# A change to a kernel

A Trainium2 kernel in Tile for eight cores. Each change is traced through the code before it is run; then its result is given, and at the end why.

## The inputs

From the reference program:

~~~python
D_MODEL = 1024
BATCH = 1
SEQ = 256
DEPTH = 2
GRID_W = 64
CTX_LEN = 256
N_EVEN = (DEPTH + 1) // 2
N_ODD = DEPTH // 2
N_MOD = 9
DEEPNORM_ALPHA = (2.0 * DEPTH) ** 0.25
DEEPNORM_BETA = (8.0 * DEPTH) ** -0.25
LN_EPS = 1e-5
RMS_EPS = 1e-6
MACARON_WEIGHT = 0.5
FFN_HIDDEN = ((8 * D_MODEL // 3 + 255) // 256) * 256
HYENA_WIDTH = D_MODEL // 2
HYENA_ORDER = 2
HYENA_FILTERS = HYENA_ORDER - 1
HYENA_PROJ = (HYENA_ORDER + 1) * HYENA_WIDTH
HYENA_BANDS = 16
HYENA_EMB = 1 + 2 * HYENA_BANDS
HYENA_FILTER_HIDDEN = 64
HYENA_FAST_DECAY = 0.3
HYENA_SLOW_DECAY = 1.5
HYENA_TARGET = 1e-2
GLA_WIDTH = D_MODEL - HYENA_WIDTH
GLA_HEADS = 4
GLA_DV = GLA_WIDTH // GLA_HEADS
GLA_DK = GLA_DV // 2
GLA_QK = GLA_HEADS * GLA_DK
GLA_RANK = 16
GLA_TAU = 16.0
GLA_CHUNK = 64
EVEN_SIZES = (HYENA_PROJ, GLA_QK, GLA_QK, GLA_WIDTH, GLA_WIDTH, GLA_RANK, GLA_RANK)
EVEN_IN = HYENA_PROJ + 2 * GLA_QK + 2 * GLA_WIDTH + 2 * GLA_RANK
ATTN_HEAD_DIM = 128
ATTN_KV_HEADS = 2
~~~

The reference program's inputs, by name, type and shape, before any split over the cores:

~~~text
x: bfloat16 [1, 256, 1024]
c: bfloat16 [1, 1024]
ctx: bfloat16 [1, 256, 1024]
c_ctx: bfloat16 [1024]
ada_w: bfloat16 [2, 1024, 9216]
ada_b: bfloat16 [2, 9216]
ln_g: bfloat16 [2, 3, 1024]
ln_b: bfloat16 [2, 3, 1024]
ffn_w1: bfloat16 [2, 2, 1024, 5632]
ffn_w2: bfloat16 [2, 2, 2816, 1024]
even_w_in: bfloat16 [1, 1024, 3104]
even_w_out: bfloat16 [1, 1024, 1024]
hyena_conv_w: bfloat16 [1, 3, 1536]
hyena_conv_b: bfloat16 [1, 1536]
hyena_f_w1: bfloat16 [1, 33, 64]
hyena_f_b1: bfloat16 [1, 64]
hyena_f_fr1: bfloat16 [1, 64]
hyena_f_w2: bfloat16 [1, 64, 64]
hyena_f_b2: bfloat16 [1, 64]
hyena_f_fr2: bfloat16 [1, 64]
hyena_f_w3: bfloat16 [1, 64, 1024]
hyena_f_b3: bfloat16 [1, 1024]
hyena_skip: bfloat16 [1, 1, 512]
gla_gate_up: bfloat16 [1, 2, 16, 256]
gla_gate_b: bfloat16 [1, 2, 256]
gla_norm_g: bfloat16 [1, 128]
attn_w_in: bfloat16 [1, 1024, 1536]
attn_w_out: bfloat16 [1, 1024, 1024]
attn_q_norm: bfloat16 [1, 128]
attn_k_norm: bfloat16 [1, 128]
~~~

## The kernel

This version passes the check below. Parts that the changes do not touch are left out, as marked.

~~~python
import math
import ml_dtypes
import numpy as np
import concourse.bass as bass
from concourse import mybir
ACT = mybir.ActivationFunctionType
ALU = mybir.AluOpType
AX = mybir.AxisListType
BF = mybir.dt.bfloat16
F32 = mybir.dt.float32
I32 = mybir.dt.int32
U16 = mybir.dt.uint16
G8 = [list(range(8))]
ALPHA = (2.0 * 2) ** 0.25
LN_EPS = 1e-5
RMS_EPS = 1e-6
FF = 2816
HF = 352
SZ = (128, 128, 96)
TWO_PI = 2.0 * math.pi
MAGIC = 12582912.0
RSQRT_SEED = float(0x5F3759DF)
def input_shard_spec():
    c8 = ("core_a", "core_b", "hbm")
    return {
        "ffn_w2": (None, None, c8, None),
        "attn_w_out": (None, c8, None),
    }
def _consts():
    f = np.float32
    L = 256
# ... lines 32 to 52 left out
    sb = (tp < tk).astype(f)
# ... lines 54 to 58 left out
    col = np.tile(np.arange(64, dtype=f), 4)
# ... lines 60 to 81 left out
def kernel(tc, ins, outs):
    nc = tc.nc
    out = outs[0]
    C = {k: nc.inline_tensor(v, name="kc_" + k) for k, v in _consts().items()}
# ... lines 86 to 90 left out
    V, S, P, T = nc.vector, nc.scalar, nc.gpsimd, nc.tensor
    from contextlib import ExitStack
    with ExitStack() as es:
# ... lines 94 to 100 left out
        def sb(name, shape, dt=BF):
            return wp.tile(list(shape), dt, name=name)
        SINGLE = ("osq", "ors", "ln_xc", "ln_rs", "snd", "rcv", "aT", "ac", "h0", "h1", "sn_", "we", "wo", "ga_", "la", "ot", "rp_", "pe", "pn")
        def rt(tag, shape, dt=BF):
            return (r1 if tag.startswith(SINGLE) else rot).tile(list(shape), dt, name=tag)
        def gu():
            return ps_gu.tile([128, 512], F32, name="gu")
        def py():
            return ps_y.tile([128, 512], F32, name="py")
        def pu():
            return ps_u.tile([128, 512], F32, name="pu")
        def pm(dt=F32):
            return ps_m.tile([128, 512 if dt == F32 else 1024], dt, name="pm")
        class Model:
            t = 0.0
            acc = 0.0
            last = None
            trig = None
            mile = None
            a0 = None
        md = Model()
        def after_(inst, other):
            tc.add_manual_dep(
                inst.ins,
                other.ins.name,
                mybir.DependencyInfo(mybir.DependencyClass.Sync, mybir.DependencyReason.DATA),
                reason="pace",
            )
        def keep_warm(n, behind=None):
            p = py()
            for i in range(n):
                x = T.matmul(p[:, 0:256], ident[:, 128:256], ident[:], start=True, stop=True)
                if i == 0 and behind is not None:
                    after_(x, behind)
            md.last = x
            md.t += 0.12 * n
        def mm(out_, lhsT, rhs, start=True, stop=True):
            n = 1
            for d in rhs.shape[1:]:
                n *= d
            md.acc += max(n, 56) * (4.0 if lhsT.dtype == F32 else 1.0) / 2400.0 * 1.2
            md.last = T.matmul(out_, lhsT, rhs, start=start, stop=stop)
        def tp(out_, in_, idn):
            md.acc += 128 / 2400.0 * 1.2
            md.last = T.transpose(out_, in_, idn)
        def after(inst, other):
            tc.add_manual_dep(
                inst.ins,
                other.ins.name,
                mybir.DependencyInfo(mybir.DependencyClass.Sync, mybir.DependencyReason.DATA),
                reason="paced load",
            )
# ... lines 153 to 157 left out
        S.dma_start(out=crow[0:8, :], in_=ins["c"].rearrange("b (k p) -> (b k) p", p=128))
        S.dma_start(out=crow[8:16, :], in_=ins["c_ctx"].rearrange("(k p) -> k p", p=128))
        ident = sb("ident", [128, 256])
        ld(out=ident[:], in_=C["pi"][:, :])
        I = ident[:, 128:256]
        PERM = ident[:, 0:128]
        groups = [(0, 0, 2), (0, 2, 3), (0, 5, 4), (1, 0, 5), (1, 5, 4)]
        ada_sb, adab_sb = {}, {}
        def load_ada(gi):
            l, s0, n = groups[gi]
            w = rt("adaw", [128, 8, n * 128])
            ada_sb[gi] = w
            bt = sb(f"adab{gi}", [1, n * 128])
            adab_sb[gi] = bt
            def piece(k0, kn):
                return lambda: [ld(out=w[:, k0 : k0 + kn, :], in_=ins["ada_w"][l, k0 * 128 : (k0 + kn) * 128, bass.ds(pid * (n * 128) + s0 * 1024, n * 128)].rearrange("(k p) f -> p k f", p=128))]
            def bias():
                return [ld(out=bt[:], in_=ins["ada_b"][l : l + 1, bass.ds(pid * (n * 128) + s0 * 1024, n * 128)])]
            ps = [(0.397 * n, piece(0, 4)), (0.397 * n, piece(4, 4)), (0.05, bias)]
            return ps
        def now(pieces):
            r = []
            for _, f in pieces:
                r += f()
            return r
        now(load_ada(0))
        xin = {}
        for st, nm in ((1, "ctx"), (0, "x")):
# ... lines 186 to 188 left out
        def load_w1(l, j):
            w = rot.tile([128, 8, 704], BF, name="w1")
            W1[l, j] = w
            def piece(h, kh):
                return lambda: [
                    ld(
                        out=w[:, kh * 4 : kh * 4 + 4, h * HF : (h + 1) * HF],
                        in_=ins["ffn_w1"][l, j, kh * 512 : kh * 512 + 512, bass.ds(pid * HF + h * FF, HF)].rearrange("(k p) f -> p k f", p=128),
                    )
                ]
            return [(1.1, piece(h, kh)) for h in range(2) for kh in range(2)]
        def load_w2(l, j):
            w = rot.tile([128, 3, 1024], BF, name="w2")
            W2[l, j] = w
            return [
                (0.8, lambda: [ld(out=w[:, 0, :], in_=ins["ffn_w2"][l, j, 0:128, :])]),
                (0.8, lambda: [ld(out=w[:, 1, :], in_=ins["ffn_w2"][l, j, 128:256, :])]),
                (0.6, lambda: [ld(out=w[0:96, 2, :], in_=ins["ffn_w2"][l, j, 256:352, :])]),
            ]
# ... lines 208 to 222 left out
        dec = sb("dec", [128, 2, 64], F32)
        CS = sb("CS", [128, 2, 512])
        GT = sb("GT", [128, 2, 2, 256])
        we = rt("we", [128, 8, 544])
        HYC, QC, GC, LC, KC, VC = 0, 192, 256, 320, 352, 416
        GUw = sb("GUw", [128, 128])
        P.memset(GUw[:], 0.0)
        GL = sb("GL", [128, 516], F32)
        TF, TB, SF, SB_ = (GL[:, i * 128 : (i + 1) * 128] for i in range(4))
        EXF, EXB = GL[:, 512:514], GL[:, 514:516]
        MK = sb("MK", [128, 256], U16)
        wo = rt("wo", [128, 2, 1024])
        RP = sb("RP", [128, 2, 256])
        def lde(c0, n, expr):
            return lambda: [ld(out=we[:, :, c0 : c0 + n], in_=ins["even_w_in"][0, :, bass.ds(expr, n)].rearrange("(k p) f -> p k f", p=128))]
        def ld_f3(h):
            return lambda: [
                ld(out=fw3[0:64, h * 64 : h * 64 + 64], in_=ins["hyena_f_w3"][0, :, bass.ds(pid * 64 + h * 512, 64)]),
                ld(out=fw3[64:65, h * 64 : h * 64 + 64], in_=ins["hyena_f_b3"][:, bass.ds(pid * 64 + h * 512, 64)]),
            ]
        def ld_gu(b0, d):
            cc = slice(d * 64, d * 64 + 64)
            return lambda: [
                ld(out=GUw[b0 + 16 * d : b0 + 16 * d + 16, cc], in_=ins["gla_gate_up"][0, d, :, bass.ds(head * 64, 64)]),
                ld(out=GUw[b0 + 32 : b0 + 33, cc], in_=ins["gla_gate_b"][0, d : d + 1, bass.ds(head * 64, 64)]),
            ]
        def one(out_, in_):
            return lambda: [ld(out=out_, in_=in_)]
# ... lines 251 to 271 left out
        for st in (0, 1):
# ... lines 273 to 302 left out
        for st in (0, 1):
# ... lines 304 to 306 left out
        for st in (0, 1):
# ... lines 308 to 320 left out
        S.dma_start(out=fT[:], in_=C["featsT"][:, :])
        fw1b, fw2b = sb("fw1b", [33, 64]), sb("fw2b", [64, 64])
        S.dma_start(out=fw1b[:], in_=ins["hyena_f_w1"][0])
        S.dma_start(out=fw2b[:], in_=ins["hyena_f_w2"][0])
# ... lines 325 to 331 left out
        def exch(dst, src, stream, **kw):
            with ExitStack() as sx:
                if md.trig is not None:
                    sx.enter_context(tc.issue_after(md.trig))
                cc = sx.enter_context(tc.collective(replica_groups=G8, shared_outs=[dst], sems=1, stream=stream))
                (r,) = cc.sems
                n = cc.remote_dma_broadcast_einops(dst, src, remote_sem=r, **kw)
                md.trig = [i for i in nc.cur_bb.bb.instructions if "HostgenTrigger" in type(i).__name__][-1]
                cc.wait_inc(r, n, acquire=[dst])
        def allgather(dst, src, stream):
            exch(dst, src, stream, repeat="R p f -> S p R f")
        def alltoall(dst, src, stream):
            exch(dst, src, stream, rearrange="R p S f -> S p R f")
        warmed = sb("warmed", [128, 8, 1], F32)
        allgather(warmed[:], warm[:], "warm")
        MODS = {}
        def ada(gi):
            l, s0, n = groups[gi]
            w, bt = ada_sb[gi], adab_sb[gi]
            p = pm()
            own = sb(f"adao{gi}", [128, n * 2], F32)
            for i in range(n):
                o = p[:, 4 * i : 4 * i + 4]
                mm(o, bt[:, i * 128 : (i + 1) * 128], one2[:], start=True, stop=False)
                for k in range(8):
                    mm(o, w[:, k, i * 128 : (i + 1) * 128], scT[:, k].rearrange("p h s -> p (h s)"), start=False, stop=(k == 7))
            V.tensor_reduce(own[:].rearrange("p (i s) -> p i s", s=2), p[:, 0 : 4 * n].rearrange("p (i h s) -> p i s h", h=2, s=2), axis=AX.X, op=ALU.add)
            full = sb(f"adaf{gi}", [128, 8, n * 2], F32)
            allgather(full[:], own[:], "ada")
            v = full[:].rearrange("p r (i s) -> p (r i) s", s=2)
            for s in range(n):
                MODS[l, s0 + s] = v[:, s * 8 : s * 8 + 8, :]
            return own
# ... lines 365 to 369 left out
        a0, a0p = {}, {}
        for st in (1, 0):
# ... lines 372 to 379 left out
        for st in (1, 0):
# ... lines 381 to 387 left out
        def load_z():
            pz = pu()
            pzb = pz[:].bitcast(BF)[:, 0:512].rearrange("p (d t) -> p d t", d=8)
            for dt in range(8):
                tp(pzb[:, dt, :], xown[:, dt * 128 : (dt + 1) * 128], I[0:64, 0:64])
            for st in (0, 1):
                z[st] = rt(f"z{st}", [128, 8, 32], F32)
                S.copy(z[st][:], pzb[:, :, st * 32 : st * 32 + 32])
# ... lines 396 to 401 left out
        def load_parA():
            pa2 = pm(BF)
            tp(pa2[:, 0:32], rowA[:], I[0:32, 0:32])
            with tc.issue_after(md.a0.ins):
                V.tensor_copy(parA[:], pa2[:, 0:32])
        def load_parB():
            with tc.issue_after(md.a0.ins):
                V.tensor_copy(rowB[96:128, 64:128], rowB[96:128, 0:64])
            pb_ = pm(BF)
            tp(pb_[:, 0:128], rowB[:], I)
            V.tensor_copy(parB[:], pb_[:, 0:128])
        def lng(l, s):
            i = (l * 3 + s) * 8
            return parB[:, i : i + 8], parB[:, 48 + i : 56 + i]
        GATES, NEXT = {}, {}
        def prep_gate(l, s, f, E=V):
            g = sb(f"gate{l}{s}", [128, 8, 2], F32)
            E.tensor_scalar(g[:], MODS[l, 3 * s + 2], f, None, ALU.mult)
            GATES[l, s] = g
        def prep_next(l, s, l2, s2, E=V):
            g, b = lng(l, s)
            gb = g.unsqueeze(2).broadcast_to([128, 8, 2])
            bb = b.unsqueeze(2).broadcast_to([128, 8, 2])
            t = sb(f"nt{l}{s}", [128, 8, 2], F32)
            gp = sb(f"ng{l}{s}", [128, 8, 2], F32)
            bp = sb(f"nb{l}{s}", [128, 8, 2], F32)
            E.tensor_scalar(t[:], MODS[l2, 3 * s2 + 1], 1.0, None, ALU.add)
            E.tensor_tensor(out=gp[:], in0=t[:], in1=gb, op=ALU.mult)
            E.tensor_tensor(out=bp[:], in0=t[:], in1=bb, op=ALU.mult)
            E.tensor_tensor(out=bp[:], in0=bp[:], in1=MODS[l2, 3 * s2], op=ALU.add)
            NEXT[l, s] = (gp, bp)
# ... lines 433 to 438 left out
        def sine(dst, src, b, fr):
            u = rt("la", [64, 256], F32)
            w = rt("ga_a", [64, 256], F32)
            V.tensor_scalar(u[:], src, parA[0:64, b : b + 1], parA[0:64, fr : fr + 1], ALU.add, ALU.mult)
            V.tensor_scalar(w[:], u[:], 1.0 / TWO_PI, MAGIC, ALU.mult, ALU.add)
            V.tensor_scalar(w[:], w[:], -MAGIC, -TWO_PI, ALU.add, ALU.mult)
            V.tensor_tensor(w[:], w[:], u[:], ALU.add)
            V.tensor_scalar(w[:], w[:], math.pi * (1 - 1e-7), -math.pi * (1 - 1e-7), ALU.min, ALU.max)
            S.activation(dst, w[:], ACT.Sin)
        KH = {}
        invn = sb("invn", [128, 1], F32)
        def hyena_filter():
            p = pm()
            mm(p[0:64, 0:256], fw1[:], fT[:], start=True, stop=True)
            sine(hA[0:64, :], p[0:64, 0:256], 16, 17)
            yield 4.0
            p = pm()
            mm(p[0:64, 0:256], fw2[:], hA[0:64, :], start=True, stop=True)
            sine(hB[0:64, :], p[0:64, 0:256], 18, 19)
            yield 4.0
            p = pm()
            for c in range(2):
                mm(p[:, c * 128 : c * 128 + 128], hB[:, c * 128 : c * 128 + 128], fw3[:], start=True, stop=True)
            k = sb("kfb", [128, 2, 2, 64], F32)
            V.tensor_tensor(k[:], p[:, 0:256].rearrange("p (c d f) -> p c d f", c=2, d=2), dec[:].unsqueeze(2).broadcast_to([128, 2, 2, 64]), ALU.mult)
            V.memset(k[0:1, 0, 1, :], 0.0)
            kq = sb("kq", [128, 2, 2, 64], F32)
            S.activation(kq[:].rearrange("p a b c -> p (a b c)"), k[:].rearrange("p a b c -> p (a b c)"), ACT.Square)
            e = sb("ke", [128, 2, 64])
            o = sb("ko", [128, 2, 64])
            V.tensor_tensor(e[:], k[:, :, 0, :], k[:, :, 1, :], ALU.add)
            V.tensor_tensor(o[:], k[:, :, 0, :], k[:, :, 1, :], ALU.subtract)
            yield 2.0
            p = pm()
            for b0 in (0, 64):
                i = 0
                for c in range(2):
                    for d in range(2):
                        mm(p[b0 : b0 + 64, 0:1], kq[:, c, d, :], ones1[:], start=(i == 0), stop=(i == 3))
                        i += 1
            nrm = sb("nrm", [128, 1], F32)
            V.tensor_scalar(nrm[:], p[:, 0:1], 1e-6, None, ALU.add)
            rsqrt(invn[:], nrm[:], 1, "kn")
            p = pm()
            pv = p[:].rearrange("p (f r c) -> p f r c", f=2, r=2)
            for ft in range(2):
                for r, src in ((0, e), (1, o)):
                    for c in range(2):
                        mm(pv[:, ft, r, 0:64], CS[:, c, r * 256 + ft * 128 : r * 256 + ft * 128 + 128], src[:, c, :], start=(c == 0), stop=(c == 1))
            for r, nm in ((0, "KR"), (1, "KI")):
                kk = sb(nm, [128, 2, 2, 128], F32)
                KH[nm] = kk
                for ri in range(2):
                    src = pv[:, :, r, 0:64].unsqueeze(2).broadcast_to([128, 2, 2, 64])
                    dst = kk[:, :, ri, :].rearrange("p f (s c) -> p f s c", s=2)
                    if ri == 0:
                        S.copy(dst, src)
                    else:
                        V.tensor_copy(dst, src)
        def rsqrt(dst, v, n, tag):
            y = rt("rsy" + tag, [128, n], F32)
            t = rt("rst" + tag, [128, n], F32)
            V.tensor_scalar(y[:].bitcast(I32), v.bitcast(I32), -0.5, RSQRT_SEED, ALU.mult, ALU.add)
            for it in range(2):
                V.tensor_tensor(t[:], y[:], y[:], ALU.mult)
                V.scalar_tensor_tensor(t[:], t[:], -0.5, v, ALU.mult, ALU.mult)
                V.scalar_tensor_tensor(dst if it == 1 else y[:], t[:], 1.5, y[:], ALU.add, ALU.mult)
        def send_partial(st, gate, f, rcv):
            snd = rt(f"snd{st}", [128, 8, 8, 32])
            if st in zlater:
                zlater.pop(st)()
            for dp in range(4):
                p = py()
                for i in range(2):
                    f(p[:, i * 256 : (i + 1) * 256], dp * 2 + i)
                for i in range(2):
                    dt = dp * 2 + i
                    src = p[:, i * 256 : (i + 1) * 256].rearrange("p (s t) -> p s t", s=8)
                    if dp != 2:
                        S.activation(snd[:, :, dt, :], src, ACT.Copy, scale=gate[:, dt, st : st + 1])
                    else:
                        V.tensor_scalar(snd[:, :, dt, :], src, gate[:, dt, st : st + 1], None, ALU.mult)
                if dp < 3:
                    yield ("tail", 0.0)
            yield ("tail", 0.8)
            alltoall(rcv[:], snd[:].rearrange("p s d t -> p s (d t)"), f"a2a{st}")
            yield ("tail", 2.6)
        zlater = {}
        def ln_tail(st, rcv, l, s, aT, last=False):
            p = pu()
            for r in range(8):
                mm(p[:, 0:256], I, rcv[:, r, :], start=(r == 0), stop=(r == 7))
            u = rt("ln_u", [128, 8, 32], F32)
            V.scalar_tensor_tensor(u[:].rearrange("p d t -> p (d t)"), z[st][:].rearrange("p d t -> p (d t)"), ALPHA, p[:, 0:256], ALU.mult, ALU.add)
            uq = rt("ln_uq", [128, 8, 2, 32])
            V.tensor_copy(uq[:, :, 0, :], u[:])
            S.activation(uq[:, :, 1, :], u[:], ACT.Square)
            yield ("tail", 0.8)
            stt = p[:, 256:320]
            for dt in range(8):
                mm(stt, onesD[:], uq[:, dt].rearrange("p c t -> p (c t)"), start=(dt == 0), stop=(dt == 7))
            msq = rt("ln_m2", [128, 32], F32)
            S.activation(msq[:], stt[:, 0:32], ACT.Square)
            v = rt("ln_v", [128, 32], F32)
            V.scalar_tensor_tensor(v[:], stt[:, 32:64], LN_EPS, msq[:], ALU.add, ALU.subtract)
            xc = rt(f"ln_xc{st}", [128, 8, 32], F32)
            V.tensor_tensor(xc[:], u[:], stt[:, 0:32].unsqueeze(1).broadcast_to([128, 8, 32]), ALU.subtract)
            rstd = rt(f"ln_rs{st}", [128, 32], F32)
            g, b = lng(l, s)
            if not last:
                gp, bp = NEXT[l, s]
                xg = rt("ln_xg", [128, 8, 32], F32)
                V.tensor_tensor(xg[:], xc[:], gp[:, :, st].unsqueeze(2).broadcast_to([128, 8, 32]), ALU.mult)
            rsqrt(rstd[:], v[:], 32, "ln")
            rb = rstd[:].unsqueeze(1).broadcast_to([128, 8, 32])
            zn = rt(f"z{st}", [128, 8, 32], F32)
            if not last:
                t = rt("ln_t", [128, 8, 32], F32)
                V.tensor_tensor(t[:], xg[:], rb, ALU.mult)
                ao = rt("ln_ao", [128, 8, 32])
                md.mile = V.tensor_tensor(ao[:], t[:], bp[:, :, st].unsqueeze(2).broadcast_to([128, 8, 32]), ALU.add)
            n = rt("ln_n", [128, 8, 32], F32)
            def update_z():
                V.tensor_tensor(n[:], xc[:], rb, ALU.mult)
                V.tensor_tensor(n[:], n[:], g.unsqueeze(2).broadcast_to([128, 8, 32]), ALU.mult)
                V.tensor_tensor(zn[:], n[:], b.unsqueeze(2).broadcast_to([128, 8, 32]), ALU.add)
                z[st] = zn
            if last:
                update_z()
                return
            zlater[st] = update_z
            yield ("tail", 3.4)
            allgather(aT[:].rearrange("p r d t -> p r (d t)"), ao[:].rearrange("p d t -> p (d t)"), f"ag{st}")
            yield 2.9
        def ffn(st, l, j, rhs, gate):
            w1, w2 = W1[l, j], W2[l, j]
            h = rt(f"h{st}", [128, 3, 256])
            for t in range(3):
                n = SZ[t]
                p = gu()
                for e in range(2):
                    for k in range(8):
                        mm(p[0:n, e * 256 : e * 256 + 256], w1[:, k, e * HF + t * 128 : e * HF + t * 128 + n], rhs(k), start=(k == 0), stop=(k == 7))
                    if e == 0:
                        yield "mid"
                sg = rt("sg", [128, 256], F32)
                S.activation(sg[0:n, :], p[0:n, 0:256], ACT.Silu)
                V.tensor_tensor(h[0:n, t, :], sg[0:n, :], p[0:n, 256:512], ALU.mult)
                yield 0.0 if t < 2 else ("tail", 0.8)
            done(("silu", l, j, st), 0.0)
            def f(o, dt):
                for t in range(3):
                    n = SZ[t]
                    mm(o, w2[0:n, t, dt * 128 : (dt + 1) * 128], h[0:n, t, :], start=(t == 0), stop=(t == 2))
            rcv = rt(f"rcv{st}", [128, 8, 256])
            yield ("wait", ("gate", l, 0 if j == 0 else 2))
            yield from send_partial(st, GATES[l, 0 if j == 0 else 2], f, rcv)
            return rcv
        def new_aT(st):
            return rt(f"aT{st}", [128, 8, 8, 32])
        def rhs_of(aT):
            return lambda k: aT[:, :, k, :]
        def tok_contig(aT):
            ac = rt("ac", [128, 8, 256])
            V.tensor_copy(ac[:, 0:4].rearrange("p d (r t) -> p d r t", r=8), aT[:, :, 0:4, :].rearrange("p r d t -> p d r t"))
            V.tensor_copy(ac[:, 4:8].rearrange("p d (r t) -> p d r t", r=8), aT[:, :, 4:8, :].rearrange("p r d t -> p d r t"))
            return ac
        HG = {st: sb(f"HG{st}", [128, 256]) for st in (0, 1)}
        def hrow(st):
            return slice(0, 64) if st == 0 else slice(64, 128)
        def grow(st):
            return slice(64, 128) if st == 0 else slice(0, 64)
        sil = sb("sil", [128, 256], F32)
        qin, kin, vsb, exx, dS = {}, {}, {}, {}, {}
        def gla_a(st, aT, filler=None):
            rhs = rhs_of(aT)
            r = grow(st)
            lo_r = slice(64, 96) if st == 1 else slice(0, 32)
            lo_k = slice(64, 97) if st == 1 else slice(0, 33)
            p = gu()
            if st == 1:
                for k in range(8):
                    mm(p[0:96, 0:256], we[:, k, GC : GC + 96], rhs(k), start=(k == 0), stop=(k == 7))
            else:
                for k in range(8):
                    mm(p[0:32, 0:256], we[:, k, LC : LC + 32], rhs(k), start=(k == 0), stop=(k == 7))
                    mm(p[64:128, 0:256], we[:, k, GC : GC + 64], rhs(k), start=(k == 0), stop=(k == 7))
            V.tensor_copy(lo_sb[st][lo_r, :], p[lo_r, 0:256])
            gg = rt("ga_g", [128, 256], F32)
            S.copy(gg[r, :], p[r, 0:256])
            yield ("lock", 0.0)
            pqk = gu()
            for k in range(8):
                mm(pqk[0:64, 0:256], we[:, k, QC : QC + 64], rhs(k), start=(k == 0), stop=(k == 7))
                mm(pqk[64:128, 0:256], we[:, k, QC : QC + 64], rhs(k), start=(k == 0), stop=(k == 7))
            yield ("lock", 0.0)
            px = pm()
            for c in range(2):
# ... lines 637 to 642 left out
            lg = rt("lg", [128, 2, 128], F32)
            V.scalar_tensor_tensor(lg[:].rearrange("p c d -> p (c d)"), x, 0.0, la[:], ALU.min, ALU.subtract)
            for k in range(8):
                mm(pqk[0:64, 256:512], we[:, k, KC : KC + 64], rhs(k), start=(k == 0), stop=(k == 7))
                mm(pqk[64:128, 256:512], we[:, k, KC : KC + 64], rhs(k), start=(k == 0), stop=(k == 7))
            yield ("lock", 0.0)
            ac = tok_contig(aT)
            pvk = py()
            pv = pvk[:, 0:384].rearrange("p (c f) -> p c f", c=2)
            for c in range(2):
                if c == 1:
                    yield ("lock", 0.0)
                for k in range(8):
                    mm(pv[:, c, :], ac[:, k, c * 128 : c * 128 + 128], we[:, k, KC : KC + 192], start=(k == 0), stop=(k == 7))
            vsb[st] = sb(f"vsb{st}", [128, 2, 128])
            if st == 1:
                S.copy(vsb[st][:], pv[:, :, 64:192])
            else:
                S.copy(vsb[st][:, :, 0:64], pv[:, :, 128:192])
                S.copy(vsb[st][:, :, 64:128], pv[:, :, 64:128])
# ... lines 663 to 718 left out
        def states_ctx():
            for d in range(2):
                r = slice(d * 64, d * 64 + 64)
                a, b = (0, 1) if d == 0 else (1, 0)
                ec, dc = exx[1], dS[1]
                V.tensor_scalar(Sst[r, b, :], dc[r, a, :], ec[r, b, 0:1], None, ALU.mult)
                for o, q in ((0, 64), (64, 0)):
                    V.scalar_tensor_tensor(Sx[r, o : o + 64], dc[r, a, q : q + 64], ec[r, b, 1:2], dc[r, b, q : q + 64], ALU.mult, ALU.add)
        def states_main():
            for d in range(2):
                r = slice(d * 64, d * 64 + 64)
                a, b = (0, 1) if d == 0 else (1, 0)
                em, dm = exx[0], dS[0]
                V.tensor_scalar(Sst[r, 2 + a, :], Sx[r, :], em[r, a, 0:1], None, ALU.mult)
                V.scalar_tensor_tensor(S2[r, :], Sx[r, :], em[r, a, 1:2], dm[r, a, :], ALU.mult, ALU.add)
                V.tensor_scalar(Sst[r, 2 + b, :], S2[r, :], em[r, b, 0:1], None, ALU.mult)
        def gla_out(st):
            r = grow(st)
            p = gu()
            for c in range(2):
                cc = slice(c * 128, c * 128 + 128)
                mm(p[:, cc], vsb[st][:, c, :], att_sb[st][:, 0, c, :], start=True, stop=False)
                mm(p[:, cc], vsb[st][:, c, :], att_sb[st][:, 1, c, :], start=False, stop=False)
                mm(p[:, cc], Sst[:, (2 if st == 0 else 0) + c, :], qin[st][:, cc], start=False, stop=True)
            sq = rt("osq0", [128, 256])
            S.activation(sq[:], p[:, 0:256], ACT.Square)
            yield 0.7
            ms = pm()
            mm(ms[:, 0:256], onesV[:], sq[:])
            rs = rt("ors0", [128, 256], F32)
            S.activation(rs[:], ms[:, 0:256], ACT.Ln, bias=eps_rms[:])
            S.activation(rs[:], rs[:], ACT.Exp, scale=-0.5)
            t = rt("rp_t0", [128, 256], F32)
            V.scalar_tensor_tensor(t[r, :], p[r, 0:256], parB[r, 109:110], sil[r, :], ALU.mult, ALU.mult)
            V.tensor_tensor(HG[st][r, :], t[r, :], rs[r, :], ALU.mult)
            yield 1.6
        hy = {}
        def hyena_proj(aT0, aT1):
            rm, rx = rhs_of(aT0), rhs_of(aT1)
            pp = [gu(), py()]
            loc = [pp[0][:, 0:256], pp[0][:, 256:512], pp[1][:, 0:256]]
            u = [sb(f"hu{p}", [128, 256], F32) for p in range(3)]
            hy["u"] = u
            for p in range(3):
                for k in range(8):
                    w = we[:, k, HYC + 64 * p : HYC + 64 * p + 64]
                    mm(loc[p][0:64], w, rm(k), start=(k == 0), stop=(k == 7))
                    mm(loc[p][64:128], w, rx(k), start=(k == 0), stop=(k == 7))
                cw = lambda tap: parB[:, 96 + tap * 3 + p : 97 + tap * 3 + p]
                S.activation(u[p][:], loc[p], ACT.Identity, scale=cw(1), bias=parB[:, 105 + p : 106 + p])
                V.scalar_tensor_tensor(u[p][:, 1:256], loc[p][:, 0:255], cw(0), u[p][:, 1:256], ALU.mult, ALU.add)
                V.scalar_tensor_tensor(u[p][:, 0:255], loc[p][:, 1:256], cw(2), u[p][:, 0:255], ALU.mult, ALU.add)
            zb = sb("hz", [128, 256])
            hy["zb"] = zb
            V.tensor_tensor(zb[:], u[0][:], u[1][:], ALU.mult)
            zs = sb("hzs", [128, 256], F32)
            hy["zs"] = zs
            S.activation(zs[:], zb[:], ACT.Copy, scale=parB[:, 108:109])
        def hyena_rest():
            zb, zs, u = hy["zb"], hy["zs"], hy["u"]
            pt = pm(BF)
            for c in range(2):
                tp(pt[:, c * 128 : c * 128 + 128], zb[:, c * 128 : c * 128 + 128], I)
            zT = sb("hzT", [128, 2, 128])
            V.tensor_copy(zT[:].rearrange("p c f -> p (c f)"), pt[:, 0:256])
            yield 0.5
            pz = py()
            pv = pz[:].rearrange("p (f r c) -> p f r c", f=2, r=2)
            for ft in range(2):
                for r in range(2):
                    for c in range(2):
                        mm(pv[:, ft, r, :], CS[:, c, r * 256 + ft * 128 : r * 256 + ft * 128 + 128], zT[:, c, :], start=(c == 0), stop=(c == 1))
            A = sb("hA_", [128, 2, 2, 128], F32)
            B = sb("hB_", [128, 2, 2, 128], F32)
            fl = lambda t: t[:].rearrange("p f r c -> p (f r c)")
            V.tensor_tensor(fl(A), pz[:], fl(KH["KR"]), ALU.mult)
            V.tensor_tensor(fl(B), pz[:], fl(KH["KI"]), ALU.mult)
            Y = sb("hY", [128, 2, 2, 128])
            V.tensor_tensor(Y[:, :, 0, :], A[:, :, 0, :], B[:, :, 1, :], ALU.subtract)
            V.tensor_tensor(Y[:, :, 1, :], A[:, :, 1, :], B[:, :, 0, :], ALU.add)
            yield 2.2
            p = pm()
            i = 0
            for ft in range(2):
                for r in range(2):
                    mm(p[:, 0:256], Y[:, ft, r, :], GT[:, ft, r, :], start=(i == 0), stop=(i == 3))
                    i += 1
            t = sb("hyt", [128, 256], F32)
            V.scalar_tensor_tensor(t[:], p[:, 0:256], invn[:], zs[:], ALU.mult, ALU.add)
            for st in (1, 0):
                r = hrow(st)
                V.tensor_tensor(HG[st][r, :], t[r, :], u[2][r, :], ALU.mult)
            done("hy", 1.2)
        def w_out(st):
            def f(o, dt):
                mm(o, wo[:, st, dt * 128 : (dt + 1) * 128], HG[st][:])
            rcv = rt(f"rcv{st}", [128, 8, 256])
            yield from send_partial(st, GATES[0, 1], f, rcv)
            return rcv
        vat = sb("vat", [128, 4, 128])
# ... lines 819 to 836 left out
        def attn_v(st, aT):
            ac = tok_contig(aT)
            p = py()
            for c in range(2):
                for k in range(8):
                    mm(p[:, c * 128 : c * 128 + 128], ac[:, k, c * 128 : c * 128 + 128], wa[:, k, 256:384], start=(k == 0), stop=(k == 7))
            S.copy(vat[:, st * 2 : st * 2 + 2, :].rearrange("p c f -> p (c f)"), p[:, 0:256])
        def attn_ctx(aT):
            rhs = rhs_of(aT)
            p = gu()
            for k in range(8):
                mm(p[:, 0:256], wa[:, k, 128:256], rhs(k), start=(k == 0), stop=(k == 7))
            kat[1] = sb("kat1", [128, 256])
            g = rms_scale([p[:, 0:256]], "c")
            next(g)
            attn_v(1, aT)
            (rs,) = next(g)
            V.scalar_tensor_tensor(kat[1][:], p[:, 0:256], kng, rs[:], ALU.mult, ALU.mult)
            yield 0.0
        def attn_main(aT):
# ... lines 857 to 921 left out
            def f(o, dt):
                mm(o, wao[:, dt * 128 : (dt + 1) * 128], oT[:])
            rcv = rt("rcv0", [128, 8, 256])
            yield from send_partial(0, GATES[1, 1], f, rcv)
            return rcv
        DONE = {}
        LAT = {}
        AT = {}
        def done(key, lat):
            DONE[key] = md.t + md.acc + lat
        def task_ctx():
            rcv = yield from ffn(1, 0, 0, lambda k: a0[1][:, k, :], None)
            AT[1] = new_aT(1)
            yield from ln_tail(1, rcv, 0, 0, AT[1])
            yield ("wait", ("silu", 0, 0, 0))
            S.preload_act_table_set("natural_log_exp_and_others")
            yield from gla_a(1, AT[1])
            states_ctx()
            done("ctx_ga", 0.0)
            yield ("unlock", 2.0)
            yield from gla_out(1)
            done("ctx_gla", 0.0)
            yield ("wait", "hy")
            rcv = yield from w_out(1)
            AT[1] = new_aT(1)
            yield from ln_tail(1, rcv, 0, 1, AT[1])
            yield ("wait", "silu_tab")
            rcv = yield from ffn(1, 0, 1, rhs_of(AT[1]), None)
            AT[1] = new_aT(1)
            yield from ln_tail(1, rcv, 0, 2, AT[1])
            rcv = yield from ffn(1, 1, 0, rhs_of(AT[1]), None)
            AT[1] = new_aT(1)
            yield from ln_tail(1, rcv, 1, 0, AT[1])
            yield ("wait", ("silu", 1, 0, 0))
            S.preload_act_table_set("natural_log_exp_and_others")
            yield from attn_ctx(AT[1])
            done("ctx_kv", 0.0)
        def task_main():
            rcv = yield from ffn(0, 0, 0, lambda k: a0[0][:, k, :], None)
            AT[0] = new_aT(0)
            yield from ln_tail(0, rcv, 0, 0, AT[0])
            yield ("wait", "ctx_ga")
            yield from gla_a(0, AT[0], lambda: hyena_proj(AT[0], AT[1]))
            states_main()
            yield ("unlock", 0.0)
            yield from hyena_rest()
            yield 0.3
            yield from gla_out(0)
            rcv = yield from w_out(0)
            S.preload_act_table_set("silu_and_others")
            done("silu_tab", 0.0)
            AT[0] = new_aT(0)
            yield from ln_tail(0, rcv, 0, 1, AT[0])
            rcv = yield from ffn(0, 0, 1, rhs_of(AT[0]), None)
            AT[0] = new_aT(0)
            yield from ln_tail(0, rcv, 0, 2, AT[0])
            rcv = yield from ffn(0, 1, 0, rhs_of(AT[0]), None)
            AT[0] = new_aT(0)
            yield from ln_tail(0, rcv, 1, 0, AT[0])
            yield ("wait", "ctx_kv")
            rcv = yield from attn_main(AT[0])
            S.preload_act_table_set("silu_and_others")
            AT[0] = new_aT(0)
            yield from ln_tail(0, rcv, 1, 1, AT[0])
            rcv = yield from ffn(0, 1, 1, rhs_of(AT[0]), None)
            yield from ln_tail(0, rcv, 1, 2, None, last=True)
        def task_side():
            load_parA()
            fl = hyena_filter()
            next(fl)
            yield 3.9
            ada(1)
            prep_gate(0, 0, 0.5, P)
            done(("gate", 0, 0), 3.0)
            yield 0.0
            next(fl)
            yield 5.0
            load_z()
            load_parB()
            prep_next(0, 0, 0, 1, P)
            yield ("wait", ("silu", 0, 0, 0))
            yield from fl
            ada(2)
            yield 6.0
            prep_gate(0, 1, 1.0)
            prep_next(0, 1, 0, 2)
            prep_gate(0, 2, 0.5)
            done(("gate", 0, 2), 0.0)
            yield ("wait", "silu_tab")
            yield 4.0
            ada(3)
            yield 6.0
            prep_next(0, 2, 1, 0)
            prep_gate(1, 0, 0.5)
            prep_next(1, 0, 1, 1)
            done(("gate", 1, 0), 0.0)
            yield ("wait", ("silu", 1, 0, 1))
            ada(4)
            yield 6.0
            prep_gate(1, 1, 1.0)
            prep_next(1, 1, 1, 2)
            prep_gate(1, 2, 0.5)
            done(("gate", 1, 2), 0.0)
        def run(tasks):
            st = [dict(g=g, ready=r, prio=i, tail=False, wait=None) for i, (g, r) in enumerate(tasks)]
            lock = None
            owner = None
            next_load = [10.0]
            while st:
                cand = []
                for x in st:
                    if x["wait"] is not None:
                        if x["wait"] not in DONE:
                            continue
                        x["ready"] = max(x["ready"], DONE[x["wait"]])
                        x["wait"] = None
                    if lock is not None and x is not lock and not x["tail"]:
                        continue
# ... lines 1040 to 1053 left out
                while paced and md.t >= next_load[0]:
                    est, f = paced.pop(0)
                    for i in f():
                        after(i, md.last)
                    next_load[0] = max(next_load[0], md.t - 4.0) + est * PACE
                md.acc = 0.0
                x["tail"] = False
                if x is lock and owner != "long":
                    lock = None
# ... lines 1063 to 1076 left out
                elif isinstance(y, tuple) and y[0] == "unlock":
                    lock, owner = None, None
                    x["ready"] = md.t + y[1]
                elif isinstance(y, tuple) and y[0] == "tail":
                    x["tail"] = True
                    x["ready"] = md.t + y[1]
                elif isinstance(y, tuple):
                    x["wait"] = y[1]
                    x["ready"] = md.t
                else:
                    x["ready"] = md.t + y
            while paced:
                for i in paced.pop(0)[1]():
                    pass
        PACE = 1.5
        md.t = 13.0
        run([(task_side(), 13.0), (task_ctx(), 13.0), (task_main(), 13.0)])
        print("model", md.t)
        zf = sb("zf", [128, 8, 32])
        V.tensor_copy(zf[:], z[0][:])
        pobs = [py()[:].bitcast(BF), gu()[:].bitcast(BF)]
        for dt in range(8):
            tp(pobs[dt // 4][0:32, (dt % 4) * 128 : (dt % 4 + 1) * 128], zf[:, dt, :], I)
        oo = rt("snd0", [32, 1024])
        for h, tag in ((0, "we"), (1, "adaw")):
            hs = slice(h * 512, h * 512 + 512)
            (V.tensor_copy if h == 0 else S.copy)(oo[:, hs], pobs[h][0:32, 0:512])
            of = rt(tag, [32, 8, 512])
            allgather(of[:], oo[:, hs], f"ag{h}")
            nc.sync.dma_start(out=out[0].rearrange("(r p) f -> p r f", p=32)[:, :, hs], in_=of[:])
~~~

## The check

Each version is built for the chip and then run in the instruction-level simulator with its race detector on. The run must end, and the outputs must be finite and agree with the reference within bounds. A version can fail by a data race, a semaphore race, a deadlock, NaN or inf, wrong values, a read of memory that it has not written, or a refusal by the build. The simulator fills memory that was never written with NaN and refuses most reads of bytes that still belong to an earlier tile. Tile gives a tile its slot at its first write; tiles of one tag take their slots in the order in which the code first writes them, while other ready work may be reordered; a deadlock over slots is found when the kernel is built.

## Change 1, to the kernel above

~~~diff
--- before.py
+++ after.py
@@ -117,6 +117,7 @@
             last = None
             trig = None
             mile = None
+            loads = []
             a0 = None
         md = Model()
         def after_(inst, other):
@@ -223,8 +224,9 @@
         dec = sb("dec", [128, 2, 64], F32)
         CS = sb("CS", [128, 2, 512])
         GT = sb("GT", [128, 2, 2, 256])
-        we = rt("we", [128, 8, 544])
-        HYC, QC, GC, LC, KC, VC = 0, 192, 256, 320, 352, 416
+        we = rt("we", [128, 8, 736])
+        HYC, QD, QC, LP, GC, LC, KD, KC, VC = 0, 192, 256, 320, 384, 448, 480, 544, 608
+        P.memset(we[:, :, LP + 32 : LP + 64], 0.0)
         GUw = sb("GUw", [128, 128])
         P.memset(GUw[:], 0.0)
         GL = sb("GL", [128, 516], F32)
@@ -503,7 +505,7 @@
                 V.tensor_tensor(t[:], y[:], y[:], ALU.mult)
                 V.scalar_tensor_tensor(t[:], t[:], -0.5, v, ALU.mult, ALU.mult)
                 V.scalar_tensor_tensor(dst if it == 1 else y[:], t[:], 1.5, y[:], ALU.add, ALU.mult)
-        def send_partial(st, gate, f, rcv):
+        def send_partial(st, gate, f, rcv, sent=None):
             snd = rt(f"snd{st}", [128, 8, 8, 32])
             if st in zlater:
                 zlater.pop(st)()
@@ -520,6 +522,8 @@
                         V.tensor_scalar(snd[:, :, dt, :], src, gate[:, dt, st : st + 1], None, ALU.mult)
                 if dp < 3:
                     yield ("tail", 0.0)
+            if sent:
+                sent()
             yield ("tail", 0.8)
             alltoall(rcv[:], snd[:].rearrange("p s d t -> p s (d t)"), f"a2a{st}")
             yield ("tail", 2.6)
@@ -528,17 +532,21 @@
             p = pu()
             for r in range(8):
                 mm(p[:, 0:256], I, rcv[:, r, :], start=(r == 0), stop=(r == 7))
+            hp = ExitStack()
+            hp.enter_context(tc.high_priority())
             u = rt("ln_u", [128, 8, 32], F32)
             V.scalar_tensor_tensor(u[:].rearrange("p d t -> p (d t)"), z[st][:].rearrange("p d t -> p (d t)"), ALPHA, p[:, 0:256], ALU.mult, ALU.add)
             uq = rt("ln_uq", [128, 8, 2, 32])
             V.tensor_copy(uq[:, :, 0, :], u[:])
             S.activation(uq[:, :, 1, :], u[:], ACT.Square)
+            hp.close()
             yield ("tail", 0.8)
             stt = p[:, 256:320]
             for dt in range(8):
                 mm(stt, onesD[:], uq[:, dt].rearrange("p c t -> p (c t)"), start=(dt == 0), stop=(dt == 7))
             msq = rt("ln_m2", [128, 32], F32)
             S.activation(msq[:], stt[:, 0:32], ACT.Square)
+            hp.enter_context(tc.high_priority())
             v = rt("ln_v", [128, 32], F32)
             V.scalar_tensor_tensor(v[:], stt[:, 32:64], LN_EPS, msq[:], ALU.add, ALU.subtract)
             xc = rt(f"ln_xc{st}", [128, 8, 32], F32)
@@ -557,6 +565,7 @@
                 V.tensor_tensor(t[:], xg[:], rb, ALU.mult)
                 ao = rt("ln_ao", [128, 8, 32])
                 md.mile = V.tensor_tensor(ao[:], t[:], bp[:, :, st].unsqueeze(2).broadcast_to([128, 8, 32]), ALU.add)
+            hp.close()
             n = rt("ln_n", [128, 8, 32], F32)
             def update_z():
                 V.tensor_tensor(n[:], xc[:], rb, ALU.mult)
@@ -567,10 +576,10 @@
                 update_z()
                 return
             zlater[st] = update_z
-            yield ("tail", 3.4)
+            yield ("tail", 2.8)
             allgather(aT[:].rearrange("p r d t -> p r (d t)"), ao[:].rearrange("p d t -> p (d t)"), f"ag{st}")
             yield 2.9
-        def ffn(st, l, j, rhs, gate):
+        def ffn(st, l, j, rhs, gate, sent=None):
             w1, w2 = W1[l, j], W2[l, j]
             h = rt(f"h{st}", [128, 3, 256])
             for t in range(3):
@@ -592,7 +601,7 @@
                     mm(o, w2[0:n, t, dt * 128 : (dt + 1) * 128], h[0:n, t, :], start=(t == 0), stop=(t == 2))
             rcv = rt(f"rcv{st}", [128, 8, 256])
             yield ("wait", ("gate", l, 0 if j == 0 else 2))
-            yield from send_partial(st, GATES[l, 0 if j == 0 else 2], f, rcv)
+            yield from send_partial(st, GATES[l, 0 if j == 0 else 2], f, rcv, sent)
             return rcv
         def new_aT(st):
             return rt(f"aT{st}", [128, 8, 8, 32])
@@ -610,6 +619,9 @@
             return slice(64, 128) if st == 0 else slice(0, 64)
         sil = sb("sil", [128, 256], F32)
         qin, kin, vsb, exx, dS = {}, {}, {}, {}, {}
+        def lo_copy():
+            for a, b, n in ((LP, LC, 32), (QD, QC, 64), (KD, KC, 64)):
+                V.tensor_copy(we[:, :, a : a + n], we[:, :, b : b + n])
         def gla_a(st, aT, filler=None):
             rhs = rhs_of(aT)
             r = grow(st)
@@ -621,16 +633,14 @@
                     mm(p[0:96, 0:256], we[:, k, GC : GC + 96], rhs(k), start=(k == 0), stop=(k == 7))
             else:
                 for k in range(8):
-                    mm(p[0:32, 0:256], we[:, k, LC : LC + 32], rhs(k), start=(k == 0), stop=(k == 7))
-                    mm(p[64:128, 0:256], we[:, k, GC : GC + 64], rhs(k), start=(k == 0), stop=(k == 7))
+                    mm(p[:, 0:256], we[:, k, LP : LP + 128], rhs(k), start=(k == 0), stop=(k == 7))
             V.tensor_copy(lo_sb[st][lo_r, :], p[lo_r, 0:256])
             gg = rt("ga_g", [128, 256], F32)
             S.copy(gg[r, :], p[r, 0:256])
             yield ("lock", 0.0)
             pqk = gu()
             for k in range(8):
-                mm(pqk[0:64, 0:256], we[:, k, QC : QC + 64], rhs(k), start=(k == 0), stop=(k == 7))
-                mm(pqk[64:128, 0:256], we[:, k, QC : QC + 64], rhs(k), start=(k == 0), stop=(k == 7))
+                mm(pqk[:, 0:256], we[:, k, QD : QD + 128], rhs(k), start=(k == 0), stop=(k == 7))
             yield ("lock", 0.0)
             px = pm()
             for c in range(2):
@@ -643,8 +653,7 @@
             lg = rt("lg", [128, 2, 128], F32)
             V.scalar_tensor_tensor(lg[:].rearrange("p c d -> p (c d)"), x, 0.0, la[:], ALU.min, ALU.subtract)
             for k in range(8):
-                mm(pqk[0:64, 256:512], we[:, k, KC : KC + 64], rhs(k), start=(k == 0), stop=(k == 7))
-                mm(pqk[64:128, 256:512], we[:, k, KC : KC + 64], rhs(k), start=(k == 0), stop=(k == 7))
+                mm(pqk[:, 256:512], we[:, k, KD : KD + 128], rhs(k), start=(k == 0), stop=(k == 7))
             yield ("lock", 0.0)
             ac = tok_contig(aT)
             pvk = py()
@@ -753,24 +762,31 @@
             V.tensor_tensor(HG[st][r, :], t[r, :], rs[r, :], ALU.mult)
             yield 1.6
         hy = {}
-        def hyena_proj(aT0, aT1):
-            rm, rx = rhs_of(aT0), rhs_of(aT1)
+        def hyena_ctx(aT1):
+            rx = rhs_of(aT1)
             pp = [gu(), py()]
-            loc = [pp[0][:, 0:256], pp[0][:, 256:512], pp[1][:, 0:256]]
+            hy["loc"] = loc = [pp[0][:, 0:256], pp[0][:, 256:512], pp[1][:, 0:256]]
+            for p in range(3):
+                for k in range(8):
+                    w = we[:, k, HYC + 64 * p : HYC + 64 * p + 64]
+                    mm(loc[p][64:128], w, rx(k), start=(k == 0), stop=(k == 7))
+        def hyena_main(aT0):
+            rm = rhs_of(aT0)
+            loc = hy["loc"]
             u = [sb(f"hu{p}", [128, 256], F32) for p in range(3)]
             hy["u"] = u
             for p in range(3):
                 for k in range(8):
                     w = we[:, k, HYC + 64 * p : HYC + 64 * p + 64]
                     mm(loc[p][0:64], w, rm(k), start=(k == 0), stop=(k == 7))
-                    mm(loc[p][64:128], w, rx(k), start=(k == 0), stop=(k == 7))
                 cw = lambda tap: parB[:, 96 + tap * 3 + p : 97 + tap * 3 + p]
                 S.activation(u[p][:], loc[p], ACT.Identity, scale=cw(1), bias=parB[:, 105 + p : 106 + p])
-                V.scalar_tensor_tensor(u[p][:, 1:256], loc[p][:, 0:255], cw(0), u[p][:, 1:256], ALU.mult, ALU.add)
-                V.scalar_tensor_tensor(u[p][:, 0:255], loc[p][:, 1:256], cw(2), u[p][:, 0:255], ALU.mult, ALU.add)
-            zb = sb("hz", [128, 256])
-            hy["zb"] = zb
-            V.tensor_tensor(zb[:], u[0][:], u[1][:], ALU.mult)
+                with tc.high_priority():
+                    V.scalar_tensor_tensor(u[p][:, 1:256], loc[p][:, 0:255], cw(0), u[p][:, 1:256], ALU.mult, ALU.add)
+                    V.scalar_tensor_tensor(u[p][:, 0:255], loc[p][:, 1:256], cw(2), u[p][:, 0:255], ALU.mult, ALU.add)
+                    if p == 1:
+                        hy["zb"] = zb = sb("hz", [128, 256])
+                        V.tensor_tensor(zb[:], u[0][:], u[1][:], ALU.mult)
             zs = sb("hzs", [128, 256], F32)
             hy["zs"] = zs
             S.activation(zs[:], zb[:], ACT.Copy, scale=parB[:, 108:109])
@@ -780,9 +796,10 @@
             for c in range(2):
                 tp(pt[:, c * 128 : c * 128 + 128], zb[:, c * 128 : c * 128 + 128], I)
             zT = sb("hzT", [128, 2, 128])
-            V.tensor_copy(zT[:].rearrange("p c f -> p (c f)"), pt[:, 0:256])
-            yield 0.5
-            pz = py()
+            with tc.high_priority():
+                V.tensor_copy(zT[:].rearrange("p c f -> p (c f)"), pt[:, 0:256])
+            yield ("tail", 0.5)
+            pz = pu()
             pv = pz[:].rearrange("p (f r c) -> p f r c", f=2, r=2)
             for ft in range(2):
                 for r in range(2):
@@ -791,12 +808,13 @@
             A = sb("hA_", [128, 2, 2, 128], F32)
             B = sb("hB_", [128, 2, 2, 128], F32)
             fl = lambda t: t[:].rearrange("p f r c -> p (f r c)")
-            V.tensor_tensor(fl(A), pz[:], fl(KH["KR"]), ALU.mult)
-            V.tensor_tensor(fl(B), pz[:], fl(KH["KI"]), ALU.mult)
-            Y = sb("hY", [128, 2, 2, 128])
-            V.tensor_tensor(Y[:, :, 0, :], A[:, :, 0, :], B[:, :, 1, :], ALU.subtract)
-            V.tensor_tensor(Y[:, :, 1, :], A[:, :, 1, :], B[:, :, 0, :], ALU.add)
-            yield 2.2
+            with tc.high_priority():
+                V.tensor_tensor(fl(A), pz[:], fl(KH["KR"]), ALU.mult)
+                V.tensor_tensor(fl(B), pz[:], fl(KH["KI"]), ALU.mult)
+                Y = sb("hY", [128, 2, 2, 128])
+                V.tensor_tensor(Y[:, :, 0, :], A[:, :, 0, :], B[:, :, 1, :], ALU.subtract)
+                V.tensor_tensor(Y[:, :, 1, :], A[:, :, 1, :], B[:, :, 0, :], ALU.add)
+            yield ("tail", 2.2)
             p = pm()
             i = 0
             for ft in range(2):
@@ -804,10 +822,11 @@
                     mm(p[:, 0:256], Y[:, ft, r, :], GT[:, ft, r, :], start=(i == 0), stop=(i == 3))
                     i += 1
             t = sb("hyt", [128, 256], F32)
-            V.scalar_tensor_tensor(t[:], p[:, 0:256], invn[:], zs[:], ALU.mult, ALU.add)
-            for st in (1, 0):
-                r = hrow(st)
-                V.tensor_tensor(HG[st][r, :], t[r, :], u[2][r, :], ALU.mult)
+            with tc.high_priority():
+                V.scalar_tensor_tensor(t[:], p[:, 0:256], invn[:], zs[:], ALU.mult, ALU.add)
+                for st in (1, 0):
+                    r = hrow(st)
+                    V.tensor_tensor(HG[st][r, :], t[r, :], u[2][r, :], ALU.mult)
             done("hy", 1.2)
         def w_out(st):
             def f(o, dt):
@@ -933,15 +952,17 @@
             rcv = yield from ffn(1, 0, 0, lambda k: a0[1][:, k, :], None)
             AT[1] = new_aT(1)
             yield from ln_tail(1, rcv, 0, 0, AT[1])
-            yield ("wait", ("silu", 0, 0, 0))
-            S.preload_act_table_set("natural_log_exp_and_others")
-            yield from gla_a(1, AT[1])
+            yield ("wait", "main_sent")
+            lo_copy()
+            yield from gla_a(1, AT[1], lambda: hyena_ctx(AT[1]))
             states_ctx()
             done("ctx_ga", 0.0)
             yield ("unlock", 2.0)
             yield from gla_out(1)
             done("ctx_gla", 0.0)
+            yield ("wait", "main_cs")
             yield ("wait", "hy")
+            yield ("tail", 0.0)
             rcv = yield from w_out(1)
             AT[1] = new_aT(1)
             yield from ln_tail(1, rcv, 0, 1, AT[1])
@@ -957,15 +978,19 @@
             yield from attn_ctx(AT[1])
             done("ctx_kv", 0.0)
         def task_main():
-            rcv = yield from ffn(0, 0, 0, lambda k: a0[0][:, k, :], None)
+            def sent():
+                S.preload_act_table_set("natural_log_exp_and_others")
+                done("main_sent", 0.0)
+            rcv = yield from ffn(0, 0, 0, lambda k: a0[0][:, k, :], None, sent)
             AT[0] = new_aT(0)
             yield from ln_tail(0, rcv, 0, 0, AT[0])
             yield ("wait", "ctx_ga")
-            yield from gla_a(0, AT[0], lambda: hyena_proj(AT[0], AT[1]))
+            hyena_main(AT[0])
+            done("hymain", 3.0)
+            yield from gla_a(0, AT[0])
             states_main()
-            yield ("unlock", 0.0)
-            yield from hyena_rest()
-            yield 0.3
+            done("main_cs", 0.0)
+            yield ("unlock", 1.0)
             yield from gla_out(0)
             rcv = yield from w_out(0)
             S.preload_act_table_set("silu_and_others")
@@ -985,6 +1010,10 @@
             yield from ln_tail(0, rcv, 1, 1, AT[0])
             rcv = yield from ffn(0, 1, 1, rhs_of(AT[0]), None)
             yield from ln_tail(0, rcv, 1, 2, None, last=True)
+        def task_hy():
+            yield ("wait", "hymain")
+            yield ("tail", 3.0)
+            yield from hyena_rest()
         def task_side():
             load_parA()
             fl = hyena_filter()
@@ -999,8 +1028,9 @@
             load_z()
             load_parB()
             prep_next(0, 0, 0, 1, P)
-            yield ("wait", ("silu", 0, 0, 0))
+            yield ("wait", "main_sent")
             yield from fl
+            yield ("wait", "ctx_ga")
             ada(2)
             yield 6.0
             prep_gate(0, 1, 1.0)
@@ -1055,6 +1085,10 @@
                     est, f = paced.pop(0)
                     for i in f():
                         after(i, md.last)
+                        if len(md.loads) >= 2:
+                            after(i, md.loads[-2])
+                        if est > 0.3:
+                            md.loads.append(i)
                     next_load[0] = max(next_load[0], md.t - 4.0) + est * PACE
                 md.acc = 0.0
                 x["tail"] = False
@@ -1090,7 +1124,7 @@
                     pass
         PACE = 1.5
         md.t = 13.0
-        run([(task_side(), 13.0), (task_ctx(), 13.0), (task_main(), 13.0)])
+        run([(task_side(), 13.0), (task_ctx(), 13.0), (task_main(), 13.0), (task_hy(), 13.0)])
         print("model", md.t)
         zf = sb("zf", [128, 8, 32])
         V.tensor_copy(zf[:], z[0][:])
~~~

### Trace

1. The hunks, in order.
 - `md.loads` is a new list.
 - `we` grows to [128, 8, 736] with new column names, and a GpSimd memset covers 352 to 384.
 - `send_partial` and `ffn` gain a `sent` callback.
 - `ln_tail` gains high-priority regions, and its pause becomes 2.8.
 - `lo_copy` fills three column blocks of `we`; `gla_a` uses 128-wide stationary operands.
 - `hyena_proj` splits into `hyena_ctx` and `hyena_main`, with `loc` (one `gu` and one `py` bank) held across.
 - `hyena_rest` yields tails, takes `pu` and runs V work at high priority.
 - `task_ctx`, `task_main` and `task_side` wait on other keys; `task_hy` is new and fourth in `run`.
 - Paced loads gain a dependency on an earlier load.

2. Columns of `we`. HYC is 0-192, QD 192-256, QC 256-320, LP 320-384, GC 384-448, LC 448-480, KD 480-544, KC 544-608, VC 608-736. `LP : LP + 128` is 320-448: 32 low-rank columns, 32 zeros, 64 gate columns. Output rows 0-31 hold the low-rank part and rows 64-127 the gate, which match `lo_r` and `grow(0)`. `QD : QD + 128` gives q in both halves, and KD does the same for k. `GC : GC + 96` is gate then low-rank, contiguous. `KC : KC + 192` ends at 736. Every column of the tile has an intended writer.

3. Are the copied columns written before they are read? `lo_copy()` stands before `gla_a(1, ...)` in `task_ctx`. Main reaches `gla_a` only after `yield ("wait", "ctx_ga")`, which follows `gla_a(1)`. Most of the loads come from `lde`, whose calls are left out. They use an offset parameter, so the renamed constants carry through if the calls use the names. The operands are bf16 in SBUF, and a 128-column stationary operand is legal. The growth is 8 * 192 * 2 = 3072 bytes; the total cannot be formed.

4. PSUM for the split projection. `hyena_ctx` writes `loc[p][64:128]` with `start` at k = 0 and `stop` at k = 7. `hyena_main` later writes `loc[p][0:64]`. The Trainium skill's PSUM page says that a first matmul clears bits only in the quadrants it writes, so quadrants 0-1 and 2-3 stay independent. `loc[0]` and `loc[1]` share a bank, but the `loc[0]` group has stopped before `loc[1]` starts, and cleared bits leave data intact. The activation over all 128 rows follows both halves.

5. Can the held `gu` and `py` tiles block others? Their last readers are in `hyena_main`, which needs AT[0] and `we`. Main stands at `("wait", "ctx_ga")` and runs `hyena_main` as its first work after it. `gla_out(1)` needs another `gu`. The pool depths are left out, so no cycle can be shown.

6. Priority and load edges. `hp` is closed before each yield and before the `if last` return, and an ExitStack can be entered again after `close`. Each `after(i, md.loads[-2])` points to an instruction emitted earlier, so the edges alone make no cycle.

7. Python names. `GATES[0, 1]` is now made after `("wait", "ctx_ga")`, `ada(2)` and a pause of 6.0. The side task has priority index 0 and can run when main unlocks; main still has 1.0, 0.7 and 1.6 to pass before `w_out(0)`. `KH` comes from the rest of `fl`, after `main_sent`, while `hyena_rest` comes later. Both look emitted in time, though the selection lines of `run` are left out.

8. The removed sequence in `task_main`. Before, `yield from hyena_rest()` stood before `gla_out(0)` and `w_out(0)`. Now `hyena_rest` belongs to `task_hy`. Its last V instructions write `HG[st][r, :]` for `hrow(0)` = rows 0-63 and `hrow(1)` = rows 64-127. `w_out(0)` runs `mm(o, wo[:, st, ...], HG[st][:])`, all 128 rows. Context got `yield ("wait", "hy")`. Does main wait for `hy`? Its lines are `done("main_cs", 0.0)`, `yield ("unlock", 1.0)`, `yield from gla_out(0)`, `rcv = yield from w_out(0)`. No such wait stands there. Only the modelled times order the two.

9. Running the model. In one step main runs `hyena_main`, `done("hymain", 3.0)` and the first part of `gla_a(0)`, ending at `yield ("lock", 0.0)`. `task_hy` stands at `("wait", "hymain")` with `tail` False. In `run` its wait clears, but `if lock is not None and x is not lock and not x["tail"]: continue` skips it while main holds the lock. It cannot reach its own `yield ("tail", 3.0)` until the lock is free. The lock handler and the last part of `gla_a` are left out; the explicit `unlock` after `states_main()` suggests that the lock lasts until then.

10. Call the unlock time T. Main becomes ready at T + 1.0. `gla_out(0)` emits six 128-column matmuls, about 0.4 of model time, then pauses 0.7; one more matmul, about 0.13, then pauses 1.6. `w_out(0)` therefore emits its first matmuls near T + 3.8. `task_hy` takes its step at about T, gets a ready time near T + 3.0, emits two transposes, and pauses 0.5. Near T + 3.6 it emits the eight CS matmuls, about 0.5, then pauses 2.2. The writes of `HG[0][0:64, :]` are emitted near T + 6.3. Main is roughly 2.5 earlier. Context's `gla_out(1)` near T shifts both by less than one unit.

11. What does that order mean? The tile framework tracks dependencies in trace order. With the read traced first, the later write becomes a write after read, so the matmuls of `w_out(0)` run on rows 0-63 of HG[0] that nothing has written. HG comes from `sb(f"HG{st}", [128, 256])`, and no printed line initialises it. A zero there would still give wrong values.

12. Could `task_hy` run earlier? If the hidden part of `gla_a` lets the lock go between pieces, it could take its step then, and its 3.0 + 0.5 + 2.2 would overlap the rest of `gla_a`. In that case HG[0] would be written before `w_out(0)`. Context is not exposed, since `yield ("wait", "hy")` precedes `w_out(1)`.

13. Weighing. The column layout, PSUM groups and load edges hold on the printed lines. Possible slot trouble from the held banks is unproven. The strongest fault is the missing `hy` wait in main: the printed lock rule puts the write of HG[0] rows 0-63 after its read. The forecast is a read of never-written memory in `w_out(0)`, with doubt left by the hidden lock lines.

Verdict before the run: it reads memory that it has not written, or goes out of bounds (chance of passing: 39 in 100).

### Result

The version read memory that it had not written, or went out of bounds.

~~~text
concourse.bass_interp.WorkerFailure: Worker process crashed during simulation: 1 (exit code 1), 2 (exit code 1), 3 (exit code 1), 4 (exit code 1), 5 (exit code 1), 6 (exit code 1), 7 (exit code 1), 8 (exit code 1)
Worker 1 raised RuntimeError: Attempt to read data for sbuf tensor HG0_348 (id: 72) accessed memory that's partially uninitialized
(The other workers' errors are in this exception's `raised`, and on stderr.)
~~~

## Trying a fix

Steps 8 to 11 found this fault: worker 1's `HG0_348` (id 72), partially uninitialized, is `HG[0]`, whose rows 0-63 `w_out(0)` reads too early. Main needs the `hy` wait, placed after `gla_out(0)` so that this work still overlaps `task_hy`.

~~~diff
--- before.py
+++ after.py
@@ -993,4 +993,5 @@
             yield ("unlock", 1.0)
             yield from gla_out(0)
+            yield ("wait", "hy")
             rcv = yield from w_out(0)
             S.preload_act_table_set("silu_and_others")
~~~

`done("hy", 1.2)` follows both writes of `HG`, so the matmuls of `w_out(0)` are now emitted after them and depend on the write of `HG[0]`. Main has unlocked before it waits, and `task_hy` needs nothing later from main, so the wait should clear. The new order of `w_out(1)` and `w_out(0)` could expose a slot deadlock over `py` or `pu`, or another fault that the crash hid; both seem less likely than a pass. Chance of passing: 83 in 100.

The patched version passed the check.

The pass confirms that the added wait is enough under this check; the patched version was not run on a chip. It cures the fault: the wait asks only for the order that `w_out(0)` needs, and the split of `task_hy` from main stays. What it gives up is `w_out(0)` being traced ahead of `hyena_rest`, which was never sound. The slot deadlock that the forecast feared did not appear.

## Why change 1 failed

The deciding rule is Tile's: dependencies follow the order in which instructions are traced, so a write traced later cannot feed an earlier read. Before the change, `yield from hyena_rest()` stood ahead of `gla_out(0)` in the same task and gave that order. On a chip (not run) the matmul of the failing version would by the code take stale SBUF bytes, giving wrong results.

The trace in hindsight. The forecast was right, and steps 8 to 11 decided it. Two side remarks are false, and neither changes the forecast. Step 1 says that `task_main` waits on other keys, but its own `"wait"` lines are unchanged; it gained `done` calls. Step 8 says that context got `yield ("wait", "hy")`, but `task_ctx` already had that line before the change. The recount agrees: 1.0 + 0.384 + 0.7 + 0.128 + 1.6 gives about 3.8, and 3.0 + 0.128 + 0.5 + 0.512 + 2.2 gives about 6.3.

Steps 3, 5, 7, 9, 10 and 12 leaned on left-out lines: the `lde` calls, or parts of `run`, `gla_a` or the pools. The result settles step 12: the hidden lock lines did not let `hyena_rest` finish first. It also shows that the build completed, so step 5's slot doubt made no build deadlock and step 7's `GATES[0, 1]` existed when called for. The held banks of step 5 stand in the patched version too, so they were no fault under this check.

To carry over. When a producer moves out of a consumer's generator into its own scheduled task, check that every consumer, not just one, is sure to be traced after the producer. A wait on the producer's `done` key, direct or through another key that follows it, gives that order; modelled delays alone do not guarantee it.
